# A change to a kernel

A Trainium2 kernel in raw Bass. Each change is traced through the code before it is run; then its result is given, and at the end why.

## The inputs

From the reference program:

~~~python
D_MODEL = 1024
BATCH = 1
SEQ = 512
DEPTH = 1
CHUNK = 64
MIX_WIDTH = D_MODEL
HG_WIDTH = MIX_WIDTH // 2
CONV_WIDTH = MIX_WIDTH - HG_WIDTH
HG_EXPAND = 128
HG_HEADS = HG_WIDTH // HG_EXPAND
HG_DK = HG_EXPAND
HG_DV = HG_WIDTH // HG_HEADS
CONV_K = 3
N_MEM = 256
XA_HEADS = 4
XA_HEAD_DIM = D_MODEL // XA_HEADS
D_FF = ((8 * D_MODEL // 3 + 255) // 256) * 256
IN_COLS = 4 * HG_WIDTH + 3 * CONV_WIDTH
EPS = 1e-6
kernel_name = "hymba_hgrn2_shortconv_macaron_block"
_drawn_inputs = setup_inputs
def setup_inputs(seed: int = 0) -> dict:
    key = jax.random.key(seed)
    ks = iter(jax.random.split(key, 32))
    def nrm(shape, scale):
        return jax.random.normal(next(ks), shape, jnp.float32) * scale
    def gain(shape):
        return 1.0 + nrm(shape, 0.02)
    L = DEPTH
    return {
        "x": nrm((BATCH, SEQ, D_MODEL), 1.0),
        "mem": nrm((BATCH, N_MEM, D_MODEL), 1.0),
        "ffn1_norm": gain((L, D_MODEL)),
        "ffn1_w_gu": nrm((L, D_MODEL, 2 * D_FF), D_MODEL ** -0.5),
        "ffn1_w_down": nrm((L, D_FF, D_MODEL), D_FF ** -0.5),
        "mix_norm": gain((L, D_MODEL)),
        "w_in": nrm((L, D_MODEL, IN_COLS), D_MODEL ** -0.5),
        "lb_logits": nrm((DEPTH + 1, HG_WIDTH), 0.5),
        "hg_norm": gain((L, HG_DV)),
        "conv_w": nrm((L, CONV_K, CONV_WIDTH), CONV_K ** -0.5),
        "conv_norm": gain((L, CONV_WIDTH)),
        "w_out": nrm((L, MIX_WIDTH, D_MODEL), MIX_WIDTH ** -0.5),
        "xa_norm": gain((L, D_MODEL)),
        "mem_norm": gain((L, D_MODEL)),
        "xa_wq": nrm((L, D_MODEL, D_MODEL), D_MODEL ** -0.5),
        "xa_wkv": nrm((L, D_MODEL, 2 * D_MODEL), D_MODEL ** -0.5),
        "xa_wo": nrm((L, D_MODEL, D_MODEL), D_MODEL ** -0.5),
        "ffn2_norm": gain((L, D_MODEL)),
        "ffn2_w_gu": nrm((L, D_MODEL, 2 * D_FF), D_MODEL ** -0.5),
        "ffn2_w_down": nrm((L, D_FF, D_MODEL), D_FF ** -0.5),
        "final_norm": gain((D_MODEL,)),
    }
def setup_inputs(seed=0):
    import zlib
    import numpy as np
    out = dict(_drawn_inputs(seed))
    spreads = {}
    factors = {'ffn1_norm': 5.079,
     'lb_logits': 3.118,
     'hg_norm': 8.0,
     'conv_norm': 4.782,
     'xa_norm': 8.0,
     'mem_norm': 8.0,
     'ffn2_norm': 8.0,
     'final_norm': 2.952}
    for name, (base, spread) in spreads.items():
        noise = np.random.default_rng([zlib.crc32(name.encode()), seed]).standard_normal(out[name].shape)
        drawn = base * np.exp(spread * noise) if base else spread * noise
        out[name] = __import__('jax').numpy.asarray(drawn.astype(out[name].dtype))
    for name, factor in factors.items():
        out[name] = (out[name] * factor).astype(out[name].dtype)
    return out
~~~

## The kernel

This version passes the check below. Parts that the changes do not touch are left out, as marked.

~~~python
import concourse.bass as bass
from concourse import mybir
from contextlib import ExitStack
D = 1024
T = 512
KC = D // 128
FF = 2816
FC = FF // 128
HEADS = 4
CC = 4
M = 256
XH = 4
CHUNK = 128
NCH = T // CHUNK
TT = T // 128
EPS = 1e-6
HALVES = [slice(0, T // 2), slice(T // 2, T)]
SLOTS = 4
UNIT = 1024
DOWN_SPLIT = [8, 8, 6]
# ... lines 21 to 23 left out
U_FFN1 = 0
N_UP = 2 * FC
N_DOWN = KC * len(DOWN_SPLIT)
# ... lines 27 to 43 left out
U_WO = _u
U_FFN2 = U_WO + KC
U_DOWN2 = U_FFN2 + N_UP
NU = U_DOWN2 + N_DOWN
NF = 20
PRE = [6, 4]
ST = [NF - n for n in PRE]
# ... lines 51 to 57 stand in the diff
               ("hgn", 1), ("convn", CC), ("convw", 3 * CC), ("lb", 2 * HEADS)):
    PARAMS[_n] = _at
    _at += _w
NPAR = _at
HEAD_START = [1, 7, 12, 17]
HEAD_STEPS = [("A", 0), ("L", 0), ("L", 1), ("L", 2), ("K", 0), ("Q", 0), ("S", 0), ("O", 0), ("N", 0)]
STEPS = [[(kind, h, a) for h in range(HEADS) for r, (kind, a) in enumerate(HEAD_STEPS)
# ... lines 65 to 67 left out
def block_kernel(nc, w_all, x_t, mem_t, params, consts_mask, ident_d, out):
# ... lines 69 to 74 left out
    MULT, ADD, SUB = ALU.mult, ALU.add, ALU.subtract
    ctx = ExitStack()
    with ctx:
        def sb(name, shape, dt=f32, where=ctx):
            return where.enter_context(nc.sbuf_tensor(name, shape, dt))
# ... lines 80 to 87 stand in the diff
        rstd = sb("rstd", [128, T])
        acc = sb("acc", [128, T])
        sq = sb("sq", [128, 2, T])
        gbuf = sb("gbuf", [128, 2, T])
        ubuf = sb("ubuf", [128, 2, T])
        convV, lf = ubuf[:, 0, :], ubuf[:, 1, :]
        half_tanh = gbuf[:, 0, :]
# ... lines 95 to 125 stand in the diff
        mix_mem = ExitStack()
        qb = sb("qb", [128, 2, T], f32, mix_mem)
        fb = sb("fb", [128, 2, T], f32, mix_mem)
        gb = sb("gb", [128, 2, T], f32, mix_mem)
        V = sb("V", [128, TT, 512], f32, mix_mem)
# ... lines 131 to 133 left out
        attn = sb("attn", [128, TT, 128], f32, mix_mem)
        eb = sb("eb", [128, T], f32, mix_mem)
        kd = sb("kd", [128, T], f32, mix_mem)
        kdT = sb("kdT", [128, TT, 128], f32, mix_mem)
        S = sb("S", [128, NCH - 1, 128], f32, mix_mem)
# ... lines 139 to 164 left out
        bank = [ctx.enter_context(nc.psum_tensor(f"bank{i}", [128, 512], f32)) for i in range(4)]
        score_bank = [ctx.enter_context(nc.psum_tensor(f"score{i}", [128, 512], f32)) for i in range(2)]
        o_bank = ctx.enter_context(nc.psum_tensor("o_bank", [128, 512], f32))
        n_bank = ctx.enter_context(nc.psum_tensor("n_bank", [128, 512], f32))
        E_bank = [score_bank[0][:, 0:Q], bank[3][:, 0:Q]]
# ... lines 170 to 190 left out
        hi_ready = sem("hi_ready")
        lo_ready = sem("lo_ready")
        unit_used = sem("unit_used")
# ... lines 194 to 202 left out
        hid_new = sem("hid_new")
        hid_hi = sem("hid_hi")
# ... lines 205 to 250 left out
        r1_done = sem("r1_done")
# ... lines 252 to 318 left out
        def _(sp):
            sp.dma_start(par[:, :], params).then_inc(par_loaded, 16)
# ... lines 321 to 329 left out
            def whole(first, last):
                with sp.Fori(first // SLOTS, last // SLOTS) as i:
                    for c in range(SLOTS):
                        sp.wait_ge(lo_ready, i * SLOTS + (c - SLOTS + 1))
                        sp.dma_start(raw[:, c, :], w_all[bass.ds(i * SLOTS + c, 1), :, :].rearrange("a p n -> p (a n)"))\
                          .then_inc(raw_loaded[c], 16)
            def pairs(u0, which):
                for j in range(ST[which]):
                    u, p = u0 + 2 * (PRE[which] + j), j % 2
                    if j < 2:
                        sp.wait_ge(lo_ready, u - 2)
# ... lines 341 to 345 left out
                    sp.dma_start(raw[:, 2 * p, :], w_all[u, :, :]).then_inc(raw_loaded[2 * p], 16)
                    sp.dma_start(a22[p], w_all[u + 1, :, T:2 * T]).then_inc(a22_loaded[p], 16)
                for c in range(SLOTS):
                    if c % 2 == 0:
                        sp.wait_ge(sums_made, ST[0] * which + ST[which] - 1 + c // 2)
                    sp.dma_start(raw[:, c, :], w_all[u0 + P_UNIT + c, :, :]).then_inc(raw_loaded[c], 16)
            whole(SLOTS, 2 * PRE[0])
            pairs(U_FFN1, 0)
            whole(U_FFN1 + P_UNIT + SLOTS, U_FFN2 + 2 * PRE[1])
            pairs(U_FFN2, 1)
            whole(U_FFN2 + P_UNIT + SLOTS, NU)
            for h in range(2):
                for m in range(0, KC, 2):
                    sp.wait_ge(out_new, KC // 2 * h + m // 2 + 1)
                    sp.dma_start(out[m:m + 2, :, HALVES[h]].rearrange("a p t -> p a t"), x[:, m:m + 2, HALVES[h]])\
                      .then_inc(out_stored, 16)
# ... lines 362 to 371 stand in the diff
                    for c in range(SLOTS):
                        pool.wait_ge(hi_ready, i * SLOTS + (c + 1))
                        lo(c)
            def add_up(u0, which, j):
                p = j % 2
                u = u0 + 2 * (PRE[which] + j) + 1
                pool.wait_ge(raw_loaded[u % SLOTS], u // SLOTS * 16)
                pool.dma_start(raw[:, 2 * p + 1, :], w_all[u, :, :], accum_op=ADD).then_inc(up_added[p], 16)
            def pairs(u0, which):
                for j in range(ST[which]):
                    add_up(u0, which, j)
                pool.wait_ge(lo_ready, u0 + P_UNIT)
# ... lines 384 to 397 stand in the diff
            def ahead_loop(first, i4, c):
                u = first + c + SLOTS
# ... lines 400 to 406 stand in the diff
                nc.scalar.activation(sq[:, n % 2, :], src, ACT.Square).then_inc(sq_ready, 1)
            def new_x(phase, m, qn, split=True, i=None):
                xs = x[:, m, :] if i is None else x[:, bass.ds(i * 4 + m, 1), :].rearrange("p a t -> p (a t)")
                if i is None:
                    act.wait_ge(group_read, X_GROUP[phase] + m + 5)
                if split:
# ... lines 413 to 418 left out
                    nc.scalar.activation(dst, xs, ACT.Copy, scale=gcol).then_inc(x_hi, 1)
# ... lines 420 to 423 left out
            def link(ins):
                own[0] += 1
                ins.then_inc(act_step, 1)
# ... lines 427 to 433 left out
            def ffn(norm, which):
                u0, g0, hb = (U_FFN1, G_UP1, 0) if which == 0 else (U_FFN2, G_UP2, FC)
                n0 = ST[0] * which
                pre, st, old = PRE[which], ST[which], OLD[which]
                def silu(j):
                    act.wait_ge(group_read, g0 + 2 * j + 5)
                    nc.scalar.activation(gbuf[:, j % 2, :], gbuf[:, j % 2, :], ACT.Silu).then_inc(silu_ready, 1)
                def silu_new(j):
                    act.wait_ge(unit_used, u0 + 2 * j + 1)
                    if j < old + 2:
                        act.wait_ge(hid_new, OLD[0] * which + j - 1)
                    nc.scalar.activation(gbuf[:, j % 2, :], bank[(g0 + 2 * j) % 4][:, :], ACT.Silu).then_inc(silu_ready, 1)
                def x_split(i):
# ... lines 447 to 449 left out
                    else:
                        act.wait_ge(unit_used, u0 + 2 * old)
                    nc.scalar.activation(xh[:, 2 * i:2 * i + 2, :], xn[:, 2 * i:2 * i + 2, :], ACT.Copy).then_inc(xn_hi, 1)
                def t_split(o):
                    act.wait_ge(t_new, 4 * which + o + 1)
                    nc.scalar.activation(t_h[o], t_f[o], ACT.Copy).then_inc(t_hi, 1)
                def a22_split(p, at, used):
                    act.wait_ge(a22_loaded[p], at)
                    act.wait_ge(unit_used, used)
                    nc.scalar.activation(a22_h[p], a22[p], ACT.Copy).then_inc(a22_hi, 1)
                def g2_split(u, at, used):
# ... lines 461 to 467 stand in the diff
                    us = u0 + 2 * (pre + j)
                    act.wait_ge(sums_made, n + 1)
                    act.wait_ge(unit_used, u + us)
                    nc.scalar.activation(sum_h, sums, ACT.Copy).then_inc(sums_hi, 1)
                    act.wait_ge(r1_done, n + 1)
                    nc.scalar.activation(p1[p], E_bank[p], ACT.Copy).then_inc(p1_kept, 1)
                    if i is None:
                        ahead(us - 2)
                    else:
                        ahead_loop(us - 2, u, 0)
                    if j < st - 1:
                        at = 16 * ((j + 1) // 2 + 1 + ST[0] // 2 * which)
                        g2_split(us + 3, at if i is None else i * 16 + at, u + us)
                    else:
                        ahead(us - 1)
# ... lines 483 to 490 stand in the diff
                    nc.scalar.activation(v2, E_bank[p], ACT.Copy).then_inc(v2_kept, 1)
                    act.wait_ge(gate_made, n + 1)
                    nc.scalar.activation(gbuf[:, p, :], gbuf[:, p, :], ACT.Silu).then_inc(silu_ready, 1)
# ... lines 494 to 500 stand in the diff
                inverse_root(norm, rstd[:, :], n_bank[:, :], D)
                ahead(u0)
                if which == 0:
                    silu(0)
                    ahead(u0 + 1)
                    ahead(u0 + 2)
                    silu(1)
                    ahead(u0 + 3)
                    ahead(u0 + 4)
                    ahead(u0 + 5)
# ... lines 511 to 524 left out
                else:
# ... lines 526 to 531 left out
                    ahead(u0 + 3)
# ... lines 533 to 535 left out
                    ahead(u0 + 4)
                    g2_split(u0 + 2 * pre + 1, 16 * (1 + ST[0] // 2 * which), u0 + 6)
                    a22_split(0, 16 * (1 + ST[0] // 2 * which), u0 + 5)
                    silu_new(3)
                with act.Fori(0, (st - 2) // 2) as i:
                    pair(0, i)
                    pair(1, i)
# ... lines 543 to 548 stand in the diff
                    hid_split(n)
                silu_new(NF)
                ahead(up)
                for n in range(5, 8):
                    hid_split(n)
                ahead(up + 1)
                for n in range(8, NF // 2):
                    hid_split(n)
                hid_last(NF)
                silu_new(NF + 1)
                ahead(up + 2)
# ... lines 560 to 588 left out
            for k in range(KC):
                ks = slice(128 * k, 128 * k + 128)
                if k > 0:
                    act.wait_ge(piece_loaded[k], 16)
                    ins = nc.scalar.activation(wh[:, :, ks], raw[:, :, ks], ACT.Copy)
                    if k < KC - 1:
                        ins.then_inc(piece_hi, 1)
                    else:
                        ins.then_inc(hi_ready, SLOTS)
                act.wait_ge(x_loaded[k], 16)
                nc.scalar.activation(xh[:, k, :], x[:, k, :], ACT.Copy, scale=pcol("ffn1", k)).then_inc(x_hi, 1)
# ... lines 600 to 604 left out
            nc.scalar.activation(lbs[:, 1:3, :], lbs[:, 1:3, :], ACT.Exp).then_inc(lb_exp, 1)
# ... lines 606 to 678 left out
            for kind, i in XA_ORDER + [("T", 3), ("O", 3)]:
# ... lines 680 to 703 left out
                if kind == "O":
                    act.wait_ge(n_done, N["O", i] + 1)
                    for d, bk in enumerate((o_bank, n_bank)):
                        nc.scalar.activation(cat_h[:, 2 * i + d, :], bk[:, :], ACT.Copy).then_inc(cat_hi, 1)
# ... lines 708 to 713 left out
            for h, bk in enumerate((n_bank, o_bank)):
                act.wait_ge(x_half, h + 1)
                nc.scalar.activation(sq[:, 1, HALVES[h]], x[:, KC - 1, HALVES[h]], ACT.Square).then_inc(sq_half, 1)
                act.wait_ge(n_done, N["final"] + h + 1)
                link(nc.scalar.activation(rstd[:, HALVES[h]], bk[:, HALVES[h]], ACT.Ln, bias=eps, scale=1.0 / D))
                nc.scalar.activation(rstd[:, HALVES[h]], rstd[:, HALVES[h]], ACT.Exp, scale=-0.5).then_inc(rms_ready, 1)
        @block.vector
        def _(dve):
            steps = [0]
            def link(ins):
                steps[0] += 1
                ins.then_inc(dve_step, 1)
# ... lines 726 to 733 left out
            V_.memset(cols[:, :], 0.0).then_inc(c21_read, 2)
            dve.wait_ge(piece_loaded[0], 16)
            V_.tensor_copy(wh[:, :, 0:128], raw[:, :, 0:128]).then_inc(first_hi, 1)
# ... lines 737 to 741 left out
            V_.tensor_tensor(lbs[:, 2, :], l1, lbs[:, 0, :], SUB).then_inc(lb_diff, 1)
# ... lines 743 to 769 left out
            def update_x(m, g, u, scale, i=None, nd=1):
                off = 0 if i is None else i * 4
                xs = x[:, m, :] if i is None else x[:, bass.ds(i * 4 + m, 1), :].rearrange("p a t -> p (a t)")
                dve.wait_ge(unit_used, (0 if i is None else i * (4 * nd)) + (u + nd * (m + 1)))
                V_.scalar_tensor_tensor(out=xs, in0=bank[(g + m) % 4][:, :], scalar=scale, in1=xs,
                                        op0=MULT, op1=ADD).then_inc(group_read, 1)
            def ffn(norm, which):
                u0, g0, hb = (U_FFN1, G_UP1, 0) if which == 0 else (U_FFN2, G_UP2, FC)
                n0 = ST[0] * which
                pre, st, old = PRE[which], ST[which], OLD[which]
                def gate(j):
                    dve.wait_ge(unit_used, u0 + 2 * j + 1)
                    V_.tensor_tensor(gbuf[:, j % 2, :], bank[(g0 + 2 * j) % 4][:, :], rstd[:, :], MULT)\
                        .then_inc(group_read, 1)
                def up(j):
                    dve.wait_ge(unit_used, u0 + 2 * j + 2)
                    V_.scalar_tensor_tensor(out=ubuf[:, j % 2, :], in0=bank[(g0 + 2 * j + 1) % 4][:, :], scalar=-1.0,
                                            in1=rstd[:, :], op0=MULT, op1=MULT).then_inc(group_read, 1)
# ... lines 788 to 794 stand in the diff
                    V_.scalar_tensor_tensor(out=dst, in0=bank[(g0 + 2 * j + 1) % 4][:, :], scalar=-1.0,
                                            in1=gbuf[:, j % 2, :], op0=MULT, op1=MULT).then_inc(group_read, 2)
                def x_norm(k):
                    V_.scalar_tensor_tensor(out=xn[:, k, :], in0=x[:, k, :], scalar=pcol(norm, k), in1=rstd[:, :],
                                            op0=MULT, op1=MULT).then_inc(xn_new, 1)
                def x_low(i):
                    dve.wait_ge(xn_hi, 4 * which + i + 1)
                    two = slice(2 * i, 2 * i + 2)
                    V_.tensor_tensor(xl[:, two, :], xn[:, two, :], xh[:, two, :].bitcast(f32), SUB).then_inc(xn_lo, 2)
                B11, B12, B21, B22 = xn[:, 0:4, 0:Q], xn[:, 0:4, Q:T], xn[:, 4:8, 0:Q], xn[:, 4:8, Q:T]
                def t_make(o):
                    if o == 0:
                        dve.wait_ge(xn_new, KC * which + KC)
                        ins = V_.tensor_tensor(t_f[0], B11, B12, SUB)
                    elif o == 1:
                        dve.wait_ge(t_new, 4 * which + 1)
                        ins = V_.scalar_tensor_tensor(out=t_f[1], in0=t_f[0], scalar=-1.0, in1=B22, op0=MULT, op1=SUB)
                    elif o == 2:
                        ins = V_.tensor_tensor(t_f[2], B22, B12, SUB)
                    else:
                        dve.wait_ge(t_new, 4 * which + 2)
                        ins = V_.scalar_tensor_tensor(out=t_f[3], in0=t_f[1], scalar=-1.0, in1=B21, op0=MULT, op1=SUB)
                    ins.then_inc(t_new, 1)
                def t_low(o):
                    dve.wait_ge(t_hi, 4 * which + o + 1)
                    V_.tensor_tensor(t_l[o], t_f[o], t_h[o].bitcast(f32), SUB).then_inc(t_lo, 1)
# ... lines 821 to 827 stand in the diff
                    V_.tensor_tensor(sums[:, 0:T], raw[:, 2 * p + 1, T:2 * T], raw[:, 2 * p, 0:T], ADD).then_inc(s2_made, 1)
                    dve.wait_ge(s2_made, n + 1)
                    V_.tensor_tensor(sums[:, T:2 * T], sums[:, 0:T], raw[:, 2 * p, T:2 * T], ADD).then_inc(sums_made, 1)
                def a22_low(p, n):
                    dve.wait_ge(a22_hi, n + 1)
                    V_.tensor_tensor(a22_l[p], a22[p], a22_h[p].bitcast(f32), SUB).then_inc(a22_lo, 1)
                def sums_low(n):
# ... lines 835 to 841 stand in the diff
                    dve.wait_ge(unit_used, u + (u0 + 2 * (pre + j) + 2))
                    dve.wait_ge(p5_kept, n + 1)
                    V_.tensor_tensor(ubuf[:, p, Q:T], E_bank[p], p5, ADD).then_inc(c22_read, 1)
                def hid22(j, i, n):
                    p = j % 2
                    dve.wait_ge(c22_read, n + 1)
                    dve.wait_ge(silu_ready, n + (hb - n0 + pre + 1))
                    V_.tensor_tensor(hid_part(j, i, 1), ubuf[:, p, Q:T], gbuf[:, p, Q:T], MULT)
                def hid21(j, i, n):
                    p = j % 2
                    dve.wait_ge(r4_done, n + 1)
                    ins = V_.tensor_tensor(hid_part(j, i, 0), E_bank[p], gbuf[:, p, 0:Q], MULT)
                    if j < st - 1:
                        ins.then_inc(c21_read, 1)
                    else:
                        ins.then_inc(group_read, 2)
                def c11(j, n, u):
                    p = j % 2
                    dve.wait_ge(unit_used, u + (u0 + 2 * (pre + j) + 1))
                    dve.wait_ge(p1_kept, n + 1)
                    ins = V_.tensor_tensor(gbuf[:, p, 0:Q], b_bank[p], p1[p], ADD)
                    if j == st - 1:
                        ins.then_inc(group_read, 2 * st - 2)
                def c12(j, n):
# ... lines 866 to 868 left out
                    V_.tensor_tensor(gbuf[:, p, Q:T], c_bank[p], v2, ADD).then_inc(gate_made, 1)
                def pair(j, i=None):
# ... lines 871 to 878 left out
                    us = u0 + 2 * (pre + j) + 2
# ... lines 880 to 888 left out
                if which == 0:
                    gate(0)
                    dve.wait_ge(lo_ready, u0 + SLOTS)
# ... lines 892 to 914 left out
                    up(3)
                    hid_old(3)
                    for o in range(1, 4):
                        t_make(o)
# ... lines 919 to 925 stand in the diff
                else:
                    x_norm(0)
                    x_norm(1)
                    gate(0)
                    up(0)
                    for k in range(2, 6):
                        x_norm(k)
                    dve.wait_ge(lo_ready, u0 + SLOTS)
# ... lines 934 to 941 left out
                    up(1)
# ... lines 943 to 945 left out
                    t_make(1)
                    unit_low(u0 + 7)
                    t_make(2)
# ... lines 949 to 960 stand in the diff
                    pair(2, i)
                pair(st - 1)
                c22(st - 1, n0 + st - 1, 0)
                hid22(st - 1, None, n0 + st - 1)
                clear()
# ... lines 966 to 972 stand in the diff
                    V_.tensor_tensor(hid(j)[1], ubuf[:, j % 2, :], hid(j)[0].bitcast(f32), SUB).then_inc(hid_lo, 1)
                for n in range(5):
                    hid_low(n)
                hid_direct(NF, ubuf[:, NF % 2, :])
                for n in range(5, NF // 2):
                    hid_low(n)
                hid_last(NF)
                hid_direct(NF + 1, ubuf[:, (NF + 1) % 2, :])
                hid_last(NF + 1)
                gd = g0 + N_UP
# ... lines 983 to 991 left out
            for k in range(KC):
# ... lines 993 to 997 left out
                else:
                    dve.wait_ge(hi_ready, SLOTS)
                ins = V_.tensor_tensor(wl[:, :, ks], raw[:, :, ks], wh[:, :, ks].bitcast(f32), SUB)
                if k < KC - 1:
                    ins.then_inc(piece_lo, 1)
                else:
                    ins.then_inc(lo_ready, SLOTS)
                dve.wait_ge(x_hi, k + 1)
                V_.scalar_tensor_tensor(out=xl[:, k, :], in0=x[:, k, :], scalar=pcol("ffn1", k),
                                        in1=xh[:, k, :].bitcast(f32), op0=MULT, op1=SUB).then_inc(x_lo, 1)
# ... lines 1008 to 1015 left out
            V_.tensor_scalar(lbs[:, 6, :], lbs[:, 5, :], -1.0, 1.0, MULT, ADD).then_inc(lb_ready, 1)
# ... lines 1017 to 1026 left out
            def differences(h, a):
# ... lines 1028 to 1037 left out
                V_.tensor_tensor(xx[:, :, 0, :], mid, bb[:, :, 0, :], SUB).then_inc(diff_ready, 1)
# ... lines 1039 to 1062 left out
            def step(kind, h, a):
# ... lines 1064 to 1102 left out
                if kind == "S":
                    dve.wait_ge(n_done, N["S", h] + 1)
                    for c in range(NCH - 1):
                        u = n_bank[:, 128 * c:128 * c + 128]
                        if c == 0:
                            ins = V_.tensor_copy(S[:, 0, :], u)
                        else:
                            ins = V_.scalar_tensor_tensor(out=S[:, c, :], in0=S[:, c - 1, :],
# ... lines 1111 to 1188 left out
            for m in range(KC):
# ... lines 1190 to 1196 left out
                for k in range(2 * (m - 2), 2 * (m - 1)) if 2 <= m < 6 else ():
                    dve.wait_ge(mem_hi, k + 1)
                    V_.tensor_tensor(ml[:, k, :], memf[:, k, :], mh[:, k, :].bitcast(f32), SUB).then_inc(mem_lo, 1)
# ... lines 1200 to 1204 left out
            for kind, i in XA_ORDER + [("T", 3), ("O", 3)]:
                if kind == "q":
                    g = XG["q", i]
                    dve.wait_ge(unit_used, XU["q", i] + 1)
                    V_.tensor_tensor(gbuf[:, i % 2, :], bank[g % 4][:, :], rstd[:, :], MULT).then_inc(group_read, 1)
                    dve.wait_ge(q_hi, i + 1)
                    slot = (i // 2) % 2
                    V_.tensor_tensor(qhl[:, slot, 1, i % 2, :], gbuf[:, i % 2, :], qhl[:, slot, 0, i % 2, :].bitcast(f32),
                                     SUB).then_inc(q_lo, 1)
                if kind == "vx":
                    for t in range(2):
                        cs = slice(512 * i, 512 * i + 512)
                        dve.wait_ge(kv_hi, KC + 2 * i + t + 1)
                        V_.tensor_tensor(vxl[:, t, cs], bank[(XG["vx", i] + t) % 4][:, :],
                                         vxh[:, t, cs].bitcast(f32), SUB).then_inc(group_read, 1)
                if kind == "S":
# ... lines 1221 to 1225 left out
                    dve.wait_ge(p_exp, TT * (i + 1))
# ... lines 1227 to 1244 left out
            for h in range(2):
                if h == 0:
                    dve.wait_ge(half_done, 1)
                else:
                    dve.wait_ge(unit_used, NU)
# ... lines 1250 to 1259 left out
                xs = x[:, KC - 2, HALVES[h]]
                V_.tensor_tensor(xs, xs, inv, MULT)
                xs = x[:, KC - 1, HALVES[h]]
# ... lines 1263 to 1265 left out
        def _(pe):
            def product(out_, a, b_, first, last):
                nc.tensor.matmul(out_, a[0], b_[0], start=first, stop=False)
                nc.tensor.matmul(out_, a[0], b_[1], start=False, stop=False)
# ... lines 1270 to 1275 stand in the diff
                pe.wait_ge(group_read, g + 1)
                for k in range(KC):
                    if x_phase is not None:
                        pe.wait_ge(x_lo, KC * x_phase + k + 1)
                    if ready is not None:
                        pe.wait_ge(ready[0], ready[1] + k + 1)
                    last = product(bank[g % 4][:, 0:cols_], wpair(slot, 128 * k, 128 * k + 128),
# ... lines 1283 to 1285 left out
                last.then_inc(unit_used, 1)
# ... lines 1287 to 1305 left out
            def ffn(which, norm, qn):
# ... lines 1307 to 1309 left out
                pre, st, old = PRE[which], ST[which], OLD[which]
                if which == 0:
# ... lines 1312 to 1330 left out
                    pe.wait_ge(lo_ready, SLOTS)
                    pe.wait_ge(x_lo, KC)
                    for c in range(SLOTS):
# ... lines 1334 to 1336 left out
                        last.then_inc(unit_used, 1)
                else:
                    for ks in (range(KC - 1), range(KC - 1, KC)):
                        for c in range(2):
                            pe.wait_ge(lo_ready, u0 + c + 1)
# ... lines 1342 to 1346 left out
                            if k == KC - 1:
                                last.then_inc(unit_used, 1)
# ... lines 1349 to 1356 left out
                def seven(out_, a, at, b_, cols_, first):
                    for k in range(4):
                        ks = slice(at + 128 * k, at + 128 * k + 128)
                        bh, bl = b_[0][:, k, cols_], b_[1][:, k, cols_]
                        nc.tensor.matmul(out_, a[0][:, ks], bh, start=first and k == 0, stop=False, skip_group_check=True)
                        nc.tensor.matmul(out_, a[0][:, ks], bl, start=False, stop=False, skip_group_check=True)
                        last = nc.tensor.matmul(out_, a[1][:, ks], bh, start=False, stop=k == 3, skip_group_check=True)
                    return last
                lower, upper = (xh[:, 0:4, :], xl[:, 0:4, :]), (xh[:, 4:8, :], xl[:, 4:8, :])
                left, right, every = slice(0, Q), slice(Q, T), slice(0, Q)
                def tt(o):
                    return t_h[o], t_l[o]
                def first_product(j, n, u):
                    p = j % 2
                    pe.wait_ge(lo_ready, u + (u0 + 2 * (pre + j) + 1))
# ... lines 1372 to 1383 stand in the diff
                    pe.wait_ge(t_lo, 4 * which + 1)
                    seven(c_bank[p], g2, T, tt(0), every, True).then_inc(r5_done, 1)
                    pe.wait_ge(sums_lo, n + 1)
                    pe.wait_ge(p1_kept, n + 1)
                    pe.wait_ge(t_lo, 4 * which + 2)
                    seven(E_bank[p], g3, 0, tt(1), every, False).then_inc(r6_done, 1)
                    pe.wait_ge(p5_kept, n + 1)
                    seven(c_bank[p], g3, T, upper, right, False).then_inc(r3_done, 1)
                    pe.wait_ge(v2_kept, n + 1)
                    pe.wait_ge(t_lo, 4 * which + 3)
                    seven(E_bank[p], g2, 0, tt(2), every, False).then_inc(unit_used, 1)
# ... lines 1395 to 1401 left out
                    seven(E_bank[p], (a22_h[p], a22_l[p]), 0, tt(3), every, False).then_inc(r4_done, 1)
# ... lines 1403 to 1410 left out
                ud, gd, nd = u0 + N_UP, g0 + N_UP, len(DOWN_SPLIT)
                def down(m, i=None):
                    pe.wait_ge(group_read, (0 if i is None else i * 4) + (gd + m + 1))
                    j = 0
                    for c, n in enumerate(DOWN_SPLIT):
                        u = ud + m * nd + c
                        pe.wait_ge(lo_ready, (0 if i is None else i * (4 * nd)) + (u + 1))
# ... lines 1418 to 1423 left out
                        last.then_inc(unit_used, 1)
# ... lines 1425 to 1431 left out
                for h in range(2):
                    pe.wait_ge(group_read, gd + KC + h)
                    j = 0
                    for c, n in enumerate(DOWN_SPLIT):
                        u = ud + (KC - 1) * nd + c
# ... lines 1437 to 1443 stand in the diff
                                final_sum(0)
                        if h == 1:
                            last.then_inc(unit_used, 1)
                    if h == 0:
                        last.then_inc(half_done, 1)
            def final_sum(h):
# ... lines 1450 to 1452 left out
                bk = (n_bank, o_bank)[h][:, HALVES[h]]
                nc.tensor.matmul(bk, ones[:, :], acc[:, HALVES[h]], start=True, stop=False)
                pe.wait_ge(sq_half, h + 1)
                nc.tensor.matmul(bk, ones[:, :], sq[:, 1, HALVES[h]], start=False, stop=True).then_inc(n_done, 1)
# ... lines 1457 to 1460 left out
            def step(kind, h, a):
                if kind in ("L", "K", "Q"):
                    first = {"L": 2 * a - 2, "K": 4, "Q": 6}[kind]
# ... lines 1464 to 1480 left out
                if kind == "Q":
# ... lines 1482 to 1484 left out
                    n_wait(("Q", h))
# ... lines 1486 to 1489 left out
                if kind == "S":
                    pe.wait_ge(kdT_ready, h + 1)
                    pe.wait_ge(group_read, G_V + TT + 4)
# ... lines 1493 to 1516 left out
            for at, (kind, c) in enumerate(MIX_SLOTS):
                u = U_MIX + at
                if kind == "v":
                    pe.wait_ge(lo_ready, u + 1)
# ... lines 1521 to 1641 left out
            together(U_WO, G_WO, {0: xa_steps(("T", 2), ("S", 3)), 1: xa_steps(("O", 2)),
                                  2: xa_steps(("T", 3)), 3: xa_steps(("O", 3))}, KC)
# ... lines 1644 to 1647 left out
def _pack_weights(w):
# ... lines 1649 to 1654 left out
    for u0, gu, down in ((U_FFN1, w["ffn1_w_gu"][0], w["ffn1_w_down"][0]), (U_FFN2, w["ffn2_w_gu"][0], w["ffn2_w_down"][0])):
# ... lines 1656 to 1659 left out
        for m in range(KC):
            whole, at = cols128(down, m), 0
# ... lines 1662 to 1666 left out
    first = {"q": 0, "f": 4, "g": 12, "B": 16, "C": 20, "u": 24}
    for at, (kind, c) in enumerate(MIX_SLOTS):
# ... lines 1669 to 1677 left out
    for half in range(2):
# ... lines 1679 to 1710 left out
~~~

## The check

Each version is built for the chip and then run in the instruction-level simulator with its race detector on. The run must end, and the outputs must be finite and agree with the reference within bounds. A version can fail by a data race, a semaphore race, a deadlock, NaN or inf, wrong values, a read of memory that it has not written, or a refusal by the build. The simulator fills memory that was never written with NaN and refuses most reads of bytes that still belong to an earlier tile.

## Change 1, to the kernel above

~~~diff
--- before.py
+++ after.py
@@ -51,7 +51,9 @@
 OLD = [n - 2 for n in PRE]
 P_UNIT = 2 * NF
 Q = T // 2
-TILES = 26 + NF
+HID = 26
+APART = 48
+HID_AT = HID * T + 128
 PARAMS = {}
 _at = 0
 for _n, _w in (("ffn1", KC), ("mix", KC), ("xa", KC), ("ffn2", KC), ("final", KC), ("mem", KC),
@@ -80,8 +82,25 @@
         def sem(name):
             return ctx.enter_context(nc.semaphore(name))
         raw = sb("raw", [128, SLOTS, UNIT])
-        wh = sb("wh", [128, SLOTS, UNIT], f32r)
-        wl = sb("wl", [128, SLOTS, UNIT], f32r)
+        par = sb("par", [128, NPAR])
+        wh_both = sb("wh", [128, APART + SLOTS * UNIT], f32r)
+        lbs = sb("lbs", [128, 8, HEADS])
+        few = sb("few", [128, 2])
+        cols = sb("cols", [128, TT])
+        sb("room_wl", [128, 32])
+        wl_both = sb("wl", [128, APART + SLOTS * UNIT], f32r)
+        def slots(z, first):
+            return z[:, first:first + SLOTS * UNIT].rearrange("p (s n) -> p s n", s=SLOTS)
+        wh, wl = slots(wh_both, APART), slots(wl_both, APART)
+        wh_apart, wl_apart = slots(wh_both, 0), slots(wl_both, 0)
+        def for_256(u):
+            return any(at <= u < to for at, to in ((U_FFN1 + 2 * PRE[0], U_FFN1 + P_UNIT),
+                                                   (U_FFN2 + 2 * PRE[1], U_FFN2 + P_UNIT),
+                                                   (NU - len(DOWN_SPLIT), NU)))
+        def unit_hi(u):
+            return (wh_apart if for_256(u) else wh)[:, u % SLOTS, :]
+        def unit_lo(u):
+            return (wl_apart if for_256(u) else wl)[:, u % SLOTS, :]
         x = sb("x", [128, KC, T])
         xh = sb("xh", [128, KC, T], f32r)
         xl = sb("xl", [128, KC, T], f32r)
@@ -95,31 +114,31 @@
         ones = sb("ones", [128, 128])
         ident = sb("ident", [128, 128])
         masks = sb("masks", [128, MASK_COLS], u8)
-        par = sb("par", [128, NPAR])
-        lbs = sb("lbs", [128, 8, HEADS])
-        few = sb("few", [128, 2])
+        sb("room_zf", [128, 112])
         eps, one = few[:, 0:1], few[:, 1:2]
-        cols = sb("cols", [128, TT])
         ffn_mem = ExitStack()
-        zf = sb("zf", [128, TILES * T], f32, ffn_mem)
+        zf = sb("zf", [128, HID_AT + NF * T], f32, ffn_mem)
         ffn_mem.close()
-        zr = sb("zr", [128, TILES * T], f32r, ffn_mem)
+        zr = sb("zr", [128, HID_AT + NF * T], f32r, ffn_mem)
         ffn_mem.close()
         def tiles(z, first, n=1):
             return z[:, first * T:(first + n) * T]
+        def held(z, first, n=1):
+            return z[:, first * T + 128 - APART:(first + n) * T + 128 - APART]
+        def hidden(z, first, n=1):
+            return z[:, HID_AT + first * T:HID_AT + (first + n) * T]
         def by_k(ap):
             return ap.rearrange("p (k t) -> p k t", k=4)
         t_h = [by_k(tiles(zr, 2 * o, 2)) for o in range(4)]
         t_l = [by_k(tiles(zr, 8 + 2 * o, 2)) for o in range(4)]
         t_f = [by_k(tiles(zf, 8 + 2 * o, 2)) for o in range(4)]
-        sum_h, sum_l = tiles(zr, 16, 2), tiles(zr, 18, 2)
-        a22_h, a22_l = [tiles(zr, 20 + p) for p in range(2)], [tiles(zr, 22 + p) for p in range(2)]
-        a22 = [tiles(zf, 24 + p) for p in range(2)]
-        HID = 26
-        xn = tiles(zf, HID + NF - KC, KC).rearrange("p (k t) -> p k t", k=KC)
+        sum_h, sum_l = held(zr, 16, 2), held(zr, 18, 2)
+        a22_h, a22_l = [held(zr, 20 + p) for p in range(2)], [held(zr, 22 + p) for p in range(2)]
+        a22 = [held(zf, 24 + p) for p in range(2)]
+        xn = hidden(zf, NF - KC, KC).rearrange("p (k t) -> p k t", k=KC)
         def hid(j):
             if j < NF:
-                return tiles(zr, j), tiles(zr, HID + j)
+                return tiles(zr, j), hidden(zr, j)
             return tiles(zr, NF + 2 * (j - NF)), tiles(zr, NF + 2 * (j - NF) + 1)
         cat_h = sb("cat_h", [128, KC, T], f32r)
         cat_l = sb("cat_l", [128, KC, T], f32r)
@@ -362,10 +381,10 @@
             sp.wait_ge(out_stored, 16 * KC)
         @block.gpsimd
         def _(pool):
-            def lo(slot):
+            def lo(slot, h=wh, l=wl):
                 for k in range(0, KC, 2):
                     two = slice(128 * k, 128 * k + 256)
-                    ins = nc.gpsimd.tensor_tensor(wl[:, slot, two], raw[:, slot, two], wh[:, slot, two].bitcast(f32), SUB)
+                    ins = nc.gpsimd.tensor_tensor(l[:, slot, two], raw[:, slot, two], h[:, slot, two].bitcast(f32), SUB)
                 ins.then_inc(lo_ready, 1)
             def whole(first, last):
                 with pool.Fori(first // SLOTS, last // SLOTS) as i:
@@ -384,14 +403,21 @@
             pairs(U_FFN1, 0)
             whole(U_FFN1 + P_UNIT, U_FFN2 + SLOTS)
             pairs(U_FFN2, 1)
-            whole(U_FFN2 + P_UNIT, NU)
+            whole(U_FFN2 + P_UNIT, NU - SLOTS)
+            for u in range(NU - SLOTS, NU):
+                pool.wait_ge(hi_ready, u + 1)
+                if for_256(u):
+                    lo(u % SLOTS, wh_apart, wl_apart)
+                else:
+                    lo(u % SLOTS)
         @block.scalar
         def _(act):
             def hi(u):
                 slot = u % SLOTS
                 act.wait_ge(raw_loaded[slot], u // SLOTS * 16)
-                act.wait_ge(unit_used, u + 1 - SLOTS)
-                nc.scalar.activation(wh[:, slot, :], raw[:, slot, :], ACT.Copy).then_inc(hi_ready, 1)
+                nearer = for_256(u + 1 - SLOTS) and not for_256(u)
+                act.wait_ge(unit_used, u + 1 - SLOTS + nearer)
+                nc.scalar.activation(unit_hi(u), raw[:, slot, :], ACT.Copy).then_inc(hi_ready, 1)
             def ahead(u):
                 if u + SLOTS < NU:
                     hi(u + SLOTS)
@@ -400,7 +426,7 @@
                 slot = u % SLOTS
                 act.wait_ge(raw_loaded[slot], i4 * (16 // SLOTS) + 16 * (u // SLOTS))
                 act.wait_ge(unit_used, i4 + (u + 1 - SLOTS))
-                nc.scalar.activation(wh[:, slot, :], raw[:, slot, :], ACT.Copy).then_inc(hi_ready, 1)
+                nc.scalar.activation(unit_hi(u), raw[:, slot, :], ACT.Copy).then_inc(hi_ready, 1)
             def square(src, n):
                 if n >= 2:
                     act.wait_ge(sq_added, n - 1)
@@ -461,7 +487,7 @@
                     slot = u % SLOTS
                     act.wait_ge(up_added[slot // 2], at)
                     act.wait_ge(unit_used, used)
-                    nc.scalar.activation(wh[:, slot, :], raw[:, slot, :], ACT.Copy).then_inc(hi_ready, 1)
+                    nc.scalar.activation(wh_apart[:, slot, :], raw[:, slot, :], ACT.Copy).then_inc(hi_ready, 1)
                 def pair(j, i=None):
                     p = j % 2
                     n, u = (n0 + j, 0) if i is None else (i * 2 + (n0 + j), i * 4)
@@ -483,8 +509,6 @@
                     if j < st - 1:
                         at = 16 * ((j + 1) // 2 + 1 + ST[0] // 2 * which)
                         a22_split(1 - p, at if i is None else i * 16 + at, u + (us + 1))
-                    else:
-                        ahead(us)
                     act.wait_ge(r5_done, n + 1)
                     nc.scalar.activation(p5, c_bank[p], ACT.Copy).then_inc(p5_kept, 1)
                     act.wait_ge(r6_done, n + 1)
@@ -494,7 +518,7 @@
                 def hid_split(n):
                     if n == NF // 2 - 1:
                         act.wait_ge(group_read, g0 + P_UNIT + 4)
-                    nc.scalar.activation(tiles(zr, 2 * n, 2), tiles(zf, HID + 2 * n, 2), ACT.Copy).then_inc(hid_hi, 2)
+                    nc.scalar.activation(tiles(zr, 2 * n, 2), hidden(zf, 2 * n, 2), ACT.Copy).then_inc(hid_hi, 2)
                 def hid_last(j):
                     act.wait_ge(group_read, g0 + 2 * j + 2 + 4)
                     nc.scalar.activation(hid(j)[0], ubuf[:, j % 2, :], ACT.Copy).then_inc(hid_hi, 1)
@@ -543,6 +567,7 @@
                 pair(st - 2)
                 pair(st - 1)
                 up = u0 + P_UNIT
+                ahead(up - 2)
                 ahead(up - 1)
                 act.wait_ge(r4_done, n0 + st)
                 for n in range(5):
@@ -788,7 +813,7 @@
                 def hid_old(j):
                     dve.wait_ge(group_read, g0 + 2 * j + 2 + 4)
                     dve.wait_ge(silu_ready, hb + j + 1)
-                    V_.tensor_tensor(tiles(zf, HID + j), ubuf[:, j % 2, :], gbuf[:, j % 2, :], MULT).then_inc(hid_new, 1)
+                    V_.tensor_tensor(hidden(zf, j), ubuf[:, j % 2, :], gbuf[:, j % 2, :], MULT).then_inc(hid_new, 1)
                 def hid_direct(j, dst):
                     dve.wait_ge(unit_used, u0 + 2 * j + 2)
                     dve.wait_ge(silu_ready, hb + j + 1)
@@ -821,7 +846,7 @@
                 def unit_low(u, off=None):
                     slot = u % SLOTS
                     dve.wait_ge(hi_ready, u + 1 if off is None else off + (u + 1))
-                    V_.tensor_tensor(wl[:, slot, :], raw[:, slot, :], wh[:, slot, :].bitcast(f32), SUB).then_inc(lo_ready, 1)
+                    V_.tensor_tensor(unit_lo(u), raw[:, slot, :], unit_hi(u).bitcast(f32), SUB).then_inc(lo_ready, 1)
                 def sums_make(p, n, refill=True):
                     if refill:
                         dve.wait_ge(sums_lo, n)
@@ -835,7 +860,7 @@
                     dve.wait_ge(sums_hi, n + 1)
                     V_.tensor_tensor(sum_l, sums, sum_h.bitcast(f32), SUB).then_inc(sums_lo, 1)
                 def hid_part(j, i, half):
-                    at = (HID + pre + j) * T + Q * half
+                    at = HID_AT + (pre + j) * T + Q * half
                     return zf[:, at:at + Q] if i is None else zf[:, bass.ds(i * (2 * T) + at, Q)]
                 def c22(j, n, u):
                     p = j % 2
@@ -919,7 +944,7 @@
                     unit_low(u0 + 10)
                     t_low(0)
                     t_low(1)
-                    hid_direct(4, tiles(zf, HID + 4))
+                    hid_direct(4, hidden(zf, 4))
                     unit_low(u0 + 11)
                     t_low(2)
                     t_low(3)
@@ -949,12 +974,12 @@
                     t_make(3)
                     for o in range(4):
                         t_low(o)
-                    hid_direct(2, tiles(zf, HID + 2))
+                    hid_direct(2, hidden(zf, 2))
                 unit_low(u0 + 2 * pre)
                 unit_low(u0 + 2 * pre + 1)
                 sums_make(0, n0, False)
                 a22_low(0, n0)
-                hid_direct(pre - 1, tiles(zf, HID + pre - 1))
+                hid_direct(pre - 1, hidden(zf, pre - 1))
                 pair(0)
                 with dve.Fori(0, (st - 2) // 2) as i:
                     pair(1, i)
@@ -966,7 +991,7 @@
                 hid21(st - 1, None, n0 + st - 1)
                 def hid_low(n):
                     dve.wait_ge(hid_hi, hb + 2 * n + 2)
-                    V_.tensor_tensor(tiles(zr, HID + 2 * n, 2), tiles(zf, HID + 2 * n, 2),
+                    V_.tensor_tensor(hidden(zr, 2 * n, 2), hidden(zf, 2 * n, 2),
                                      tiles(zr, 2 * n, 2).bitcast(f32), SUB).then_inc(hid_lo, 2)
                 def hid_last(j):
                     dve.wait_ge(hid_hi, hb + j + 1)
@@ -1270,6 +1295,8 @@
                 return nc.tensor.matmul(out_, a[1], b_[0], start=False, stop=last)
             def wpair(slot, lo, hi_):
                 return wh[:, slot, lo:hi_], wl[:, slot, lo:hi_]
+            def wpair_256(slot, lo, hi_):
+                return wh_apart[:, slot, lo:hi_], wl_apart[:, slot, lo:hi_]
             def group(u, g, x_phase=None, src=(xh, xl), cols_=T, ready=None, release=None):
                 slot = u % SLOTS
                 pe.wait_ge(lo_ready, u + 1)
@@ -1372,12 +1399,12 @@
                     pe.wait_ge(c21_read, n + (1 - which))
                     if p == 1:
                         pe.wait_ge(group_read, g0 + 2 * pre + 4)
-                    seven(E_bank[p], (wh[:, 2 * p, :], wl[:, 2 * p, :]), 0, lower, left, True).then_inc(r1_done, 1)
+                    seven(E_bank[p], (wh_apart[:, 2 * p, :], wl_apart[:, 2 * p, :]), 0, lower, left, True).then_inc(r1_done, 1)
                 def pair(j, i=None):
                     p = j % 2
                     n, u = (n0 + j, 0) if i is None else (i * 2 + (n0 + j), i * 4)
-                    g1 = wh[:, 2 * p, :], wl[:, 2 * p, :]
-                    g2 = wh[:, 2 * p + 1, :], wl[:, 2 * p + 1, :]
+                    g1 = wh_apart[:, 2 * p, :], wl_apart[:, 2 * p, :]
+                    g2 = wh_apart[:, 2 * p + 1, :], wl_apart[:, 2 * p + 1, :]
                     g3 = sum_h, sum_l
                     seven(b_bank[p], g1, T, upper, left, True).then_inc(unit_used, 1)
                     pe.wait_ge(lo_ready, u + (u0 + 2 * (pre + j) + 2))
@@ -1437,7 +1464,7 @@
                         if h == 0:
                             pe.wait_ge(lo_ready, u + 1)
                         for k in range(n):
-                            last = product(bank[(gd + KC - 1 + h) % 4][:, HALVES[h]], wpair(u % SLOTS, 128 * k, 128 * k + 128),
+                            last = product(bank[(gd + KC - 1 + h) % 4][:, HALVES[h]], wpair_256(u % SLOTS, 128 * k, 128 * k + 128),
                                            (hid(j)[0][:, HALVES[h]], hid(j)[1][:, HALVES[h]]), j == 0, j == FC - 1)
                             j += 1
                             if h == 1 and j == 6:
~~~

### Trace

1. The diff, in order.
 - Constants: `TILES` becomes `HID = 26`, `APART = 48` and `HID_AT = HID * T + 128` = 13440.
 - `wh` and `wl` become two views each of one tensor of 4144 columns. The usual view starts at 48, the `_apart` view at 0. `for_256`, `unit_hi` and `unit_lo` choose between them. `par`, `lbs`, `few` and `cols` move, and padding is added.
 - `zf`/`zr` grow by 128 columns. `held` shifts tiles by 80 columns, and `hidden` starts at `HID_AT`.
 - Pool: `lo` takes views, and the last four units leave the `Fori`.
 - ACT: `hi` gains `nearer`, `ahead_loop` and `g2_split` use the chosen view, and `ahead(us)` becomes `ahead(up - 2)` after the pairs.
 - DVE: `unit_low` and the hid names follow the views.
 - PE: `wpair_256` serves the last product, and the pairs use `_apart`.

2. Geometry of the views. Usual slot s holds columns [48+1024s, 1072+1024s). Apart slot s holds [1024s, 1024s+1024). So apart slot s covers the last 48 columns of usual slot s-1, and usual slot s covers the first 48 of apart slot s+1. Neighbouring units conflict only where the ranges change.

3. Entering FFN1's apart range, does unit 12 or 13 overwrite live data? `for_256` starts at 0+2*6 = 12, slot 0, columns [0,1024). It touches only usual slot 0, unit 8. `hi(12)` waits `unit_used` 9, so units 0 to 8 are used. Unit 13 takes [1024,2048): usual slot 0's tail (unit 8) and slot 1 (unit 9). `act.wait_ge(unit_used, used)` in the second FFN's form is `u0 + 6` for unit u0+9, so units up to u0+5 are used, which are exactly the residents of slots 0 and 1. The FFN1 call lies in left-out lines.

4. Leaving the range at u0+40: `nearer = for_256(u + 1 - SLOTS) and not for_256(u)`.
 - Unit 40 writes [48,1072), touching apart slot 1, unit 37. It waits `unit_used` 40-3+1 = 38, so unit 37 is used.
 - Unit 41 waits 39, and unit 42 waits 40. Unit 43 has u-3 = 40, which is not apart, and waits 40.
 - `lo(40)` writes the same columns of `wl` after `hi_ready` 41, which follows that wait.

 This edge closes.

5. Does the extra one deadlock ACT? In the last pair, us = u0+38. `ahead(us - 2)` needs 38, which the line above it already waits for. `ahead(us - 1)` needs 39, given by `seven(b_bank[p], g1, T, upper, left, True).then_inc(unit_used, 1)`, issued before PE waits for `p1_kept` or `p5_kept`. Unit 42 now needs 40, given by `seven(E_bank[p], g2, 0, tt(2)...)`, which needs ACT's `p5_kept` and `v2_kept`. That would hang at the old place. The removed `ahead(us)` therefore runs after `pair(st - 1)` as `ahead(up - 2)`, and up-2 = u0+38 gives unit u0+42. The order 40, 41, 42, 43 of `hi_ready` is kept.

6. Middle trips: `ahead_loop(us - 2, u, 0)` evaluates `unit_hi` on the first trip's unit, u0+2*(pre+j)+2, which is apart. The last looped j is st-3, giving u0+36, still apart. `g2_split(us + 3)` in the non-loop `pair(st - 2)` gives u0+39, apart. PE reads `wh_apart` for all of them, so writers and reader agree.

7. The `zf`/`zr` moves. t tiles end at 8192, and `held` 16 starts at 8272. `a22` ends at 26*512+80 = 13392, below 13440. `xn` and `hidden(zf, 12..19)` keep one origin, and `hid_part` uses `HID_AT`. `tiles(zr, 20)` now shares 80 columns with `sum_l` ([9296,10320)). Those writes come after `act.wait_ge(r4_done, n0 + st)` and the last pair, so `sum_l` is dead. `hid(21)` ends at 24*512 = 12288, and `a22_l` is dead too. Growth is about 368 words, roughly 1.5 KB per partition; the total cannot be formed.

8. The third range: `(NU - len(DOWN_SPLIT), NU)` is NU-3 to NU-1. `whole(…, NU)` steps by four, so NU is a multiple of 4, and NU-3 sits in slot 1. Unlike the other two, this range starts off slot 0. Apart slot 1 is [1024,2048), and usual slot 0, holding NU-4, is [48,1072). Columns [1024,1072) are shared between neighbouring units. Is NU-4 still live there?

9. PE's side: NU-4 is the third unit of m = 6, with `DOWN_SPLIT` length 6, so products read 6*128 = 768 columns, [48,816). The shared columns are 976 to 1023 of the slot, which PE does not read. Values are safe.

10. Pool's side: `lo(u % SLOTS)` for NU-4 runs `for k in range(0, KC, 2)`, all eight chunks. Its last chunk is `two` = 768 to 1024, which reads `wh` columns [816,1072). It starts on `hi_ready` >= NU-3, that is, after `hi(NU-4)`. The very next unit, `hi(NU-3)` on ACT, writes `wh_apart` slot 1, [1024,2048). What orders this write after Pool's read?

11. Its waits:
 - `raw_loaded[1]`: SP issued that load after `lo_ready` >= (NU-3)-3 = NU-6, covering lows only to NU-7.
 - `unit_used` >= NU-3+1-4 = NU-6, plus `nearer`. `for_256(NU-6)` is false, so 0 is added. Units to NU-7 are used, which again needs lows only to NU-7.

 Nothing printed in `hi` requires `lo_ready` = NU-3, the end of `lo(NU-4)`. The Trainium skill's overview says the engines run in parallel and synchronise only through semaphores. ACT's write of [1024,1072) and Pool's read of it are unordered.

12. Could ACT's earlier waits supply the order? The `ahead` calls of the second down projection are in lines left out. A prefetch of NU-3 by `ahead(NU-7)` belongs to m = 5, before x piece 6 is updated. Nothing printed there waits for NU-4's low. In `wl`, the overlap is Pool writing after Pool, which no printed wait orders either, and for NU-4 PE does not read it. Besides the earlier units of their own slots, NU-2 and NU-1 overlap only tails of NU-7 and NU-6. `hi(NU-2)` waits NU-5, so NU-6 and below are used, and `hi(NU-1)` waits NU-4, so NU-5 is used. Only the slot 0 and 1 boundary is open.

13. Weighing: the two Strassen boundaries close through the slot 0 start and `nearer`. The final boundary relies on PE's unused columns, but Pool's full-width `lo` still reads them while ACT may write `wh_apart` slot 1. No value should change, since the damaged low columns go unread. The expected failure is a data race reported on 48 columns of `wh`, unless an unprinted wait on ACT orders it.

Verdict before the run: it fails with a data race (chance of passing: 30 in 100).

### Result

The version failed with a data race.

~~~text
RaceCondition: Single-core race (core 0)
WRITE(wh) without proper synchronization with prior op READ(wh) which is Pool instruction #559, but this WRITE is only synchronized with Pool instructions through #547.
Prior Instruction I-521 :  PL TensorTensor out=[dt.float32r@wl_set+816:[[4144, 128], [1, 256]]] in=[dt.float32@raw_set+768:[[4096, 128], [1, 256]], dt.float32@wh_set+816:[[4144, 128], [1, 256]]] op=AluOpType.subtract  update:S[lo_ready]++1
Current Instruction I-1847 : ACT Activation wait:S[unit_used]>=198 out=[dt.float32r@wh_set+1024:[[4144, 128], [1, 1024]]] in=[dt.float32@raw_set+1024:[[4096, 128], [1, 1024]], 0, 1, 0] func=ActivationFunctionType.Copy  update:S[hi_ready]++1
~~~

## Trying a fix

Steps 8 to 13 found this. The awaited 198 is `u + 1 - SLOTS`, so the ACT write at `wh_set+1024` is `hi(201)`; the Pool read at `wh_set+816` is `lo(200)`'s last chunk. ACT must wait for `lo_ready` 201 where the apart range starts off slot 0.

~~~diff
--- before.py
+++ after.py
@@ -416,4 +416,6 @@
                 slot = u % SLOTS
                 act.wait_ge(raw_loaded[slot], u // SLOTS * 16)
+                if slot and for_256(u) and not for_256(u - 1):
+                    act.wait_ge(lo_ready, u)
                 nearer = for_256(u + 1 - SLOTS) and not for_256(u)
                 act.wait_ge(unit_used, u + 1 - SLOTS + nearer)
~~~

`lo_ready` 201 means `lo(200)` has finished reading, so `hi(201)` can write the 48 shared columns. Through `hi_ready` the wait also orders the two overlapping `wl` writes. `lo(200)` needs only `hi(200)`, issued earlier on ACT, so no cycle appears. Both Strassen ranges start in slot 0 and gain no wait. The remaining risk is a later fault hidden by this one, in the final units or the left-out lines. Chance of passing: 88 in 100.

The patched version passed the check.

The pass confirms that the `lo_ready` wait supplies the missing order without a deadlock; the patched version was not run on a chip. It cures the fault. Of all units, only 201 meets the new condition, so the two Strassen ranges are untouched. Given up is the overlap of `hi(201)` with `lo(200)`. Another way to mend it is to narrow both ACT's `hi(200)` and Pool's call for unit 200, of which PE reads just 768 columns.

## Why change 1 failed

Engines are ordered only by semaphores, as the Trainium skill's overview states, and the report shows that a reader counts even where its result goes unused. Before the change the slots were disjoint, and a wait for the earlier unit of the same slot was enough to protect these lines.

The order is missing on a chip too, but by the code the race should not alter the output (not run): the only result it can spoil is `wl` columns 1024 to 1071, which PE does not read for NU-4 and which `lo(NU-3)` rewrites.

The trace in hindsight. The forecast was right. Steps 8 to 11 decided it: the range starting off slot 0, the full-width `lo`, and the two waits that reach lows only to NU-7. The "eight chunks" of step 10 are eight 128-column pieces taken two at a time, in four instructions. Step 3 left FFN1's entry to lines left out, and step 12 partly guessed where the left-out `ahead` calls sit. The result shows that no unprinted wait ordered the pair. The patched version keeps the entry and exit boundaries and the tile moves unchanged, so the simulator reports nothing against them.

To carry over. When two layouts of one buffer are offset so that neighbouring slots overlap, check at each switch the full width of every engine's reads and writes, including columns that the final consumer ignores, against the waits of each writer that enters the shared columns.
